# A change to a kernel

A Trainium2 kernel in Tile for eight cores. Each change is traced through the code before it is run; then its result is given, and at the end why.

## The inputs

From the reference program:

~~~python
D_MODEL = 1024
BATCH = 1
SEQ = 2048
DEPTH = 1
DEC_BATCH = 1
DEC_SEQ = 256
PAST_LEN = 128
MIX_WIDTH = D_MODEL
MLA_HEADS = 8
QK_NOPE_DIM = 64
QK_ROPE_DIM = 32
V_HEAD_DIM = 64
Q_LORA_RANK = 256
KV_LORA_RANK = 128
KV_A_DIM = KV_LORA_RANK + QK_ROPE_DIM
QK_HEAD_DIM = QK_NOPE_DIM + QK_ROPE_DIM
MLA_WIDTH = MLA_HEADS * V_HEAD_DIM
ROPE_THETA = 10000.0
Q_BLOCK = 128
SSD_HEADS = 8
SSD_HEAD_DIM = 64
SSD_WIDTH = SSD_HEADS * SSD_HEAD_DIM
SSD_GROUPS = 2
HEADS_PER_GROUP = SSD_HEADS // SSD_GROUPS
D_STATE = 128
D_CONV = 5
CHUNK = 128
CONV_DIM = SSD_WIDTH + 2 * SSD_GROUPS * D_STATE
D_IN_PROJ = Q_LORA_RANK + KV_A_DIM + SSD_WIDTH + CONV_DIM + 2 * SSD_HEADS
IN_SPLITS = [Q_LORA_RANK,
             Q_LORA_RANK + KV_A_DIM,
             Q_LORA_RANK + KV_A_DIM + SSD_WIDTH,
             Q_LORA_RANK + KV_A_DIM + SSD_WIDTH + CONV_DIM]
D_FF = -(-8 * D_MODEL // (3 * 256)) * 256
EPS = 1e-6
kernel_name = 'hymba_mla_ssd_bidir_encoder'
~~~

## The kernel

This version passes the check below. Parts that the changes do not touch are left out, as marked.

~~~python
import random
import ml_dtypes
import numpy as np
import concourse.bass as bass
import concourse.tile as tile
from concourse import mybir
from concourse.libnrt import PhysicalAddress
from concourse.replica_groups import crosses_d2d, dma_engine_bitmask_d2d, logical_to_physical_core_id
F32, BF, FH = mybir.dt.float32, mybir.dt.bfloat16, mybir.dt.float16
AF, ALU, AX = mybir.ActivationFunctionType, mybir.AluOpType, mybir.AxisListType
GROUPS = [list(range(8))]
EPS = 1e-6
NT = 296
SEGS = ((2, 0, 256), (262, 256, 32))
GU0 = (9, 9, 9, 11, 13, 13, 13, 13, 15, 17, 17)
TOK = ((0, 2, 128), (1, 130, 128), (2, 262, 32))
def input_shard_spec():
    return {}
def _core_table():
    pos = np.arange(2048, dtype=np.float32)
    inv = np.float32(10000.0) ** (-np.arange(0, 32, 2, dtype=np.float32) / np.float32(32))
    ang = pos[:, None] * inv[None, :].astype(np.float32)
# ... lines 23 to 26 left out
    for c in range(8):
        cols = np.concatenate([np.arange(256 * c, 256 * c + 256), np.arange(32 * c, 32 * c + 32)])
        out[c, :, 0:288] = np.tile(c32[:, cols], (4, 1))
        out[c, :, 288:576] = np.tile(s32[:, cols], (4, 1))
# ... lines 31 to 36 left out
def _phys(logical, node):
    return PhysicalAddress.from_phys(logical_to_physical_core_id(logical, node), node_id=node)
def _engines(a, b):
    return dma_engine_bitmask_d2d() if crosses_d2d(a.pnc, b.pnc) else 0xFFFF
def _masks():
    s = np.arange(128)[:, None]
    l = np.arange(128)[None, :]
    up, lo, one = (l >= s).astype(np.float32), (l <= s).astype(np.float32), np.ones((128, 128), np.float32)
    return np.concatenate([up, one, lo, up, one, lo], 1).astype(ml_dtypes.bfloat16)
class Packer:
    def __init__(self):
        self.items = []
    def add(self, name, nbytes, t0, t1):
        self.items.append([name, (nbytes + 31) // 32 * 32, t0, t1, None])
    def _place(self, order):
        placed = []
        for it in order:
            cand = sorted({0} | {p[4] + p[1] for p in placed})
            for off in cand:
                if all(p[3] <= it[2] or it[3] <= p[2] or off + it[1] <= p[4] or p[4] + p[1] <= off for p in placed):
                    it[4] = off
                    break
            placed.append(it)
        return max(p[4] + p[1] for p in placed), {p[0]: p[4] for p in placed}
    def pack(self):
        rng = random.Random(7)
        best = None
        for t in range(400):
            e, w = rng.uniform(0.2, 2.0), rng.uniform(0.0, 0.6)
            order = sorted(self.items, key=lambda i: (-(i[1] * (i[3] - i[2]) ** e) * (1 + w * (rng.random() if t else 0)), i[0]))
            r = self._place(order)
            if best is None or r[0] < best[0]:
                best = r
        self.total = best[0]
        return best[1]
def kernel(tc, ins, outs, dbg=None):
    nc = tc.nc
    pe, act, dve, pool = nc.tensor, nc.scalar, nc.vector, nc.gpsimd
    P = Packer()
    for name, nb, t0, t1 in (
# ... lines 77 to 82 left out
        ("r1", 2 * 576, 2, 3), ("r2", 2 * 576, 2, 3), ("dtr", 1152, 3, 4), ("dt1", 1152, 3, 4), ("dA", 1152, 3, 4), ("Pm", 1152, 3, 4), ("Ar", 1152, 3, 4),
        ("xb", 3 * 608, 2, 8.2), ("u", 3 * 608, 2, 8.2), ("th", 3 * 608, 2, 8.2), ("tz", 2 * 2048, 8.3, 8.6), ("st2", 288 * 4, 3, 5), ("stc", 3 * 128 * 4, 3, 9),
# ... lines 85 to 88 left out
        ("pT", 2 * 4096, 4, 17), ("osb", 2 * 1024, 4, 18), ("osbs", 1024, 8, 11), ("y", 2 * 2048, 9, 13), ("mn", 3 * 1024, 9, 18), ("junkm", 2 * 1024, 9, 24),
        ("w_out", 8 * 1024 * 2, 9, 18), ("mixT", 8 * 288 * 2, 9, 18), ("xn2", 2 * 2048, 9, 18),
        ("ds", 1024, 9, 24), ("x1", 3 * 1024 * 4, 9, 24), ("h2A", 8 * 160 * 2, 9, 19), ("h2B", 8 * 128 * 2, 9, 23), ("actA", 22 * 160 * 2, 9, 24), ("actB", 22 * 128 * 2, 19, 24),
        ("sg", 3 * 320, 9, 23), ("su", 3 * 320, 9, 23), ("yo", 2 * 2048, 21, 24), ("g00", 8 * 1024 * 2, 21, 24), ("g20", 8 * 1024 * 2, 22, 24), *((f"g1{q}", 8 * 256 * 2, 23, 24) for q in range(4)),
        *((f"gu{p}", 2 * 8 * 256 * 2, GU0[p], 21 if p < 6 else 23) for p in range(11)),
        *((f"wd{p}", 2 * 1024 * 2, 18, 24) for p in range(11)),
    ):
        P.add(name, nb, t0, t1)
    offs = P.pack()
    tab_d = nc.inline_tensor(_core_table(), name="core_table")
    msk_d = nc.inline_tensor(_masks(), name="mask_table")
    scr = nc.dram_tensor("scr_rows", [16, 288], F32)
# ... lines 101 to 108 left out
    ):
        def T(name, shape, dt, bufs=1):
            return big.tile(shape, dt, name=name, tag=name, offset=offs[name], bufs=bufs)
        def PA(shape, dt=F32, name="pa"):
            return psA.tile(shape, dt, name=name, tag="A")
        def PB(shape, dt=F32, name="pb"):
            return psB.tile(shape, dt, name=name, tag="B")
        def PF(shape, dt=F32, name="pf"):
            return psF.tile(shape, dt, name=name, tag="F")
        def PC(shape, dt=F32, name="pc"):
            return psC.tile(shape, dt, name=name, tag=name)
        pid = nc.sync.partition_id()
# ... lines 121 to 128 left out
        epsc = cst.tile([128, 1], F32, name="epsc")
        dve.memset(epsc[:], EPS)
        warm = cst.tile([128, 1], F32, name="warm")
# ... lines 132 to 135 left out
        idn = cst.tile([128, 128], FH, name="idn")
        dve.memset(idn[:], 1.0)
        pool.affine_select(idn[:], idn[:], pattern=[[-1, 128]], compare_op=ALU.is_equal, fill=0.0, base=0, channel_multiplier=1)
        veca = cst.tile([8, 128], BF, name="veca")
        nc.gpsimd.dma_start(out=veca[:], in_=ins["attn_norm_g"][0].rearrange("(k p) -> k p", p=128))
        vec = cst.tile([77, 128], BF, name="vec")
        dve.memset(vec[:], 0.0)
        def vrow(src, r0, n):
            nc.gpsimd.dma_start(out=vec[r0:r0 + n, :], in_=src.rearrange("(k p) -> k p", p=128))
# ... lines 145 to 151 left out
        vec2 = cst.tile([16, 128], BF, name="vec2")
# ... lines 153 to 165 left out
        dsk = cst.tile([128, 8], BF, name="dsk")
# ... lines 167 to 170 left out
        gfin = cst.tile([128, 1024], BF, name="gfin")
        nc.sync.dma_start(out=gfin[:], in_=ins["final_norm_g"][:].partition_broadcast(128))
        idb = cst.tile([128, 128], BF, name="idb")
        dve.tensor_copy(idb[:], idn[:])
        idf = cst.tile([128, 128], F32, name="idf")
        dve.tensor_copy(idf[:], idn[:])
        ones = cst.tile([128, 128], BF, name="ones")
        dve.memset(ones[:], 1.0)
        mhalf = cst.tile([128, 1], F32, name="mhalf")
        dve.memset(mhalf[:], -0.5)
        onesf = cst.tile([40, 288], F32, name="onesf")
        dve.memset(onesf[:], 1.0)
        def rstd_col(ss, n, rows, name):
            r = tmp.tile([128, 1], F32, name=name, tag="rstdc", bufs=4)
            pool.tensor_scalar(out=r[0:rows], in0=ss[0:rows], scalar1=1.0 / n, scalar2=EPS, op0=ALU.mult, op1=ALU.add)
            pool.tensor_tensor(out=r[0:rows], in0=r[0:rows], in1=mhalf[0:rows], op=ALU.pow)
            return r
        K = [T(f"K{p}", [128, 8, 2, 288], FH) for p in range(4)]
        for p in range(4):
            pool.memset(K[p][96:128].rearrange("p r h f -> p (r h f)").bitcast(F32), 0.0)
        V = T("V", [128, 8, 2, 8, 65], FH)
# ... lines 192 to 200 left out
        g_attn = cst.tile([128, 8], F32, name="g_attn")
        xn = T("xn", [128, 3, 1024], FH)
        rows3 = (128, 128, 66)
        for i in (0, 1, 2):
            n = rows3[i]
            ss = tmp.tile([128, 1], F32, name="ssx", tag="ssx", bufs=4)
# ... lines 207 to 211 left out
            r = tmp.tile([128, 1], F32, name="rx", tag="rx", bufs=3)
# ... lines 213 to 220 left out
        for q, (k0, nk) in enumerate(((0, 3), (3, 3), (6, 2))):
# ... lines 222 to 252 left out
        pool.tensor_copy(wdt[:, :, 32:40], w_in[:, :, 1960:1968])
        def inproj(ps, lhs):
            for k in range(8):
                pe.matmul(ps, lhs(k), hT[:, k, :], start=(k == 0), stop=(k == 7))
        def rms_T(plist, n, gcols, outs_, name):
# ... lines 258 to 266 left out
            rs = tmp.tile([128, 3], F32, name="rs" + name, bufs=1)
# ... lines 268 to 293 left out
        cols = cst.tile([128, 77], F32, name="cols")
        dve.tensor_copy(cols[:], pvc[:, 0:77])
        g_kv = cols[:, 8:9]
        cb, dtbc, alog = cols[:, 27:35], cols[0:40, 75:76], cols[0:40, 76:77]
        g_q = cst.tile([128, 2], F32, name="g_q")
# ... lines 299 to 323 left out
        with tc.collective(replica_groups=GROUPS, shared_outs=[k[0:97] for k in K] + [V[:], Vs[:]], sems=6) as cc:
# ... lines 325 to 330 left out
            for q, t in enumerate([k[0:97] for k in K] + [V[:], Vs[:]]):
                cc.wait_inc(sm[q], inc[q], acquire=[t])
        dg = T("dg", [128, 8, 5, 128], BF)
        cwv = cols[:, 35:75].rearrange("p (t j) -> p j t", j=8)
        for j in (0, 4, 5, 1, 2, 3, 6, 7):
            pool.tensor_tensor(out=dg[:, j], in0=idb[:].unsqueeze(1).to_broadcast([128, 5, 128]), in1=cwv[:, j].unsqueeze(2).to_broadcast([128, 5, 128]), op=ALU.mult)
        cbh = cst.tile([128, 8], F32, name="cbh")
# ... lines 338 to 359 left out
        pool.memset(qaug[96:128].rearrange("p h f -> p (h f)").bitcast(F32), 0.0)
        pdt = PF([40, NT], F32, "pdt")
        inproj(pdt[:], lambda k: wdt[:, k, :])
        for j in range(4):
            ps = PF([128, 288], F32, "pqn")
# ... lines 365 to 368 left out
        for i in range(2):
# ... lines 370 to 377 left out
            dve.tensor_tensor(out=r1[:], in0=pr[:], in1=tab[:, 0:288], op=ALU.mult)
            dve.tensor_tensor(out=r2[:], in0=pw[:], in1=tab[:, 288:576], op=ALU.mult)
            for j in range(4):
                q = slice(32 * j, 32 * j + 32)
                dve.tensor_tensor(out=qaug[64:96, 4 * i + j], in0=r1[q], in1=r2[q], op=ALU.add)
        st2 = T("st2", [128, 288], F32)
        dve.memset(st2[:], 0.0)
        dtr = T("dtr", [40, 288], F32)
        ea = cst.tile([40, 1], F32, name="ea")
        for a, b, w in SEGS:
            dve.tensor_scalar(out=dtr[:, b:b + w], in0=pdt[:, a:a + w], scalar1=dtbc, scalar2=None, op0=ALU.add)
        dt1 = T("dt1", [40, 288], F32)
        act.activation(dt1[:], dtr[:], AF.Abs)
        dve.scalar_tensor_tensor(out=ea[:], in0=dtr[:, 0:1], scalar=0.0, in1=alog, op0=ALU.mult, op1=ALU.add)
        act.activation(ea[:], ea[:], AF.Exp)
        act.activation(dt1[:], dt1[:], AF.Exp, scale=-1.0)
        act.activation(dt1[:], dt1[:], AF.Ln, bias=1.0)
        dve.scalar_tensor_tensor(out=st2[0:40], in0=dtr[:], scalar=0.0, in1=dt1[:], op0=ALU.max, op1=ALU.add)
        dA = T("dA", [40, 288], F32)
        dve.tensor_scalar(out=dA[:], in0=st2[0:40], scalar1=ea[:], scalar2=-1.0, op0=ALU.mult, op1=ALU.mult)
        Pm = T("Pm", [40, 288], F32)
        for b, w in ((0, 256), (256, 32)):
            dve.tensor_tensor_scan(out=Pm[:, b:b + w], data0=onesf[:, b:b + w], data1=dA[:, b:b + w], initial=0.0, op0=ALU.mult, op1=ALU.add)
        Ar = T("Ar", [40, 288], F32)
# ... lines 402 to 409 left out
        stc = T("stc", [128, 3, 128], F32)
# ... lines 411 to 415 left out
        pAs = cst.tile([128, 3, 8], F32, name="pAs")
# ... lines 417 to 419 left out
        onesq = cst.tile([40, 128], F32, name="onesq")
        dve.memset(onesq[:], 1.0)
        tdg = cst.tile([40, 2, 64], F32, name="tdg")
# ... lines 423 to 427 left out
        tot = tmp.tile([128, 2, 2, 8], F32, name="tot", bufs=1)
        dve.tensor_copy(tot[:], ptot[:].rearrange("p s (d r) -> p s d r", d=2)[:, :, :, 0:8])
        E = (T("E0", [128, 8, 384], BF), T("E1", [128, 8, 384], BF), T("Es", [32, 8, 64], BF))
# ... lines 431 to 445 left out
        cols2 = cst.tile([128, 16], F32, name="cols2")
        dve.tensor_copy(cols2[:], pv2[:])
        g_ssd, g_mla, g_ffn = cols2[:, 0:4], cols2[:, 4:8], cols2[:, 8:16]
        msk = cst.tile([128, 768], BF, name="msk")
        nc.sync.dma_start(out=msk[:], in_=msk_d[:, :])
        XT = ((0, 0, 128), (1, 128, 128), (2, 260, 32))
# ... lines 452 to 456 left out
        def states_a():
# ... lines 458 to 463 left out
            wend = tmp.tile([128, 3, 2, 8], F32, name="wend", bufs=1)
# ... lines 465 to 469 left out
            dec = tmp.tile([128, 2, 2, 8], F32, name="dec", bufs=1)
# ... lines 471 to 478 left out
        def states_b():
# ... lines 480 to 489 left out
            with tc.collective(replica_groups=GROUPS, shared_outs=[recv1[:]], sems=1) as cc:
                (s0,) = cc.sems
                i0 = cc.remote_dma_broadcast_einops(recv1[:], send1[:], remote_sem=s0, rearrange="R p S f -> S p R f")
                cc.wait_inc(s0, i0, acquire=[recv1[:]])
        def chain():
            rdec = recv1[:].bitcast(F32)
            for q in range(4):
                c0 = 64 * q
                if q % 2 == 0:
                    dve.memset(send2[:, 0, c0:c0 + 64], 0.0)
                    for c in range(7):
                        dve.scalar_tensor_tensor(out=send2[:, c + 1, c0:c0 + 64], in0=send2[:, c, c0:c0 + 64], scalar=rdec[:, c, 128 + q:129 + q], in1=recv1[:, c, c0:c0 + 64], op0=ALU.mult, op1=ALU.add)
                else:
                    dve.memset(send2[:, 7, c0:c0 + 64], 0.0)
                    for c in range(7, 0, -1):
                        dve.scalar_tensor_tensor(out=send2[:, c - 1, c0:c0 + 64], in0=send2[:, c, c0:c0 + 64], scalar=rdec[:, c, 128 + q:129 + q], in1=recv1[:, c, c0:c0 + 64], op0=ALU.mult, op1=ALU.add)
            with tc.collective(replica_groups=GROUPS, shared_outs=[recv2[:]], sems=1) as cc:
                (s0,) = cc.sems
                i0 = cc.remote_dma_broadcast_einops(recv2[:], send2[:], remote_sem=s0, rearrange="R p S f -> S p R f")
                cc.wait_inc(s0, i0, acquire=[recv2[:]])
        zs = T("zs", [128, 3, 512], BF)
        def zproj(q):
            i, a, n = TOK[q]
            ps = PF([128, 512], F32, "pz")
            for k in range(8):
                pe.matmul(ps[0:n], hT[:, k, a:a + n], w_in[:, k, 416:928], start=(k == 0), stop=(k == 7))
            tz = T("tz", [128, 512], F32, 2)
            act.activation(tz[0:n], ps[0:n], AF.Tanh, scale=0.5)
            dve.scalar_tensor_tensor(out=zs[0:n, i], in0=tz[0:n], scalar=1.0, in1=ps[0:n], op0=ALU.add, op1=ALU.mult)
        xwd = T("xwd", [128, 3, 2, 512], BF)
        xd = T("xd", [128, 3, 512], BF)
        dskf = cst.tile([128, 8], F32, name="dskf")
        pool.tensor_copy(dskf[:], dsk[:])
        eA = cst.tile([128, 3, 2, 8], F32, name="eA")
        def xscale():
            for i, a, n in XT:
                act.activation(eA[0:n, i], stv[0:n, i, 1, :, 0:8], AF.Exp, scale=-1.0)
            for i, a, n in XT:
                x3 = xtm[0:n, i, 0:512].rearrange("p (h c) -> p h c", c=64)
                for d in range(2):
                    pool.tensor_tensor(out=xwd[0:n, i, d].rearrange("p (h c) -> p h c", c=64), in0=x3, in1=stv[0:n, i, 0, d, 0:8].unsqueeze(2).to_broadcast([n, 8, 64]), op=ALU.mult)
                pool.tensor_tensor(out=xd[0:n, i].rearrange("p (h c) -> p h c", c=64), in0=x3, in1=dskf[0:n].unsqueeze(2).to_broadcast([n, 8, 64]), op=ALU.mult)
        CBm = T("CBm", [128, 2 * 2 * 384 + 128], BF)
        CB = (CBm[:, 0:768].rearrange("p (g l) -> p g l", g=2), CBm[:, 768:1536].rearrange("p (g l) -> p g l", g=2), CBm[0:32, 1536:1664].rearrange("p (g l) -> p g l", g=2))
        DL = (((0, 256, 0), (0, 128, 256)), ((128, 128, 0), (0, 256, 128)), ((256, 32, 0), (256, 32, 32)))
        def ssd_cb(i, g):
            _, a, n = XT[i]
            la, lw = (0, 256) if i < 2 else (260, 32)
            ps = PF([128, 256], F32, "pcb")
            pe.matmul(ps[0:n, 0:lw], xcT[:, 4 + g, a:a + n], xcT[:, 6 + g, la:la + lw], start=True, stop=True)
            for d, (l0, w, e0) in enumerate(DL[i]):
                p0 = l0 if i < 2 else 0
                mm = msk[0:n, 384 * i + e0:384 * i + e0 + w] if i < 2 else msk[0:32, 256 * d:256 * d + 32]
                dve.tensor_tensor(out=CB[i][0:n, g, e0:e0 + w], in0=ps[0:n, p0:p0 + w], in1=mm, op=ALU.mult)
        def ssd_mul(i, g):
            n = XT[i][2]
            sl = E[i][0:n, 4 * g:4 * g + 4]
            dve.tensor_tensor(out=sl, in0=sl, in1=CB[i][0:n, g].unsqueeze(1).to_broadcast([n, 4, 384 if i < 2 else 64]), op=ALU.mult)
        mixT = T("mixT", [128, 8, 288], FH)
        def mix_a(src, i, n):
            ss = tmp.tile([128, 1], F32, name="ssm", tag="ssm", bufs=4)
            junk = T("junkm", [128, 512], BF, 2)
            act.activation(junk[0:n], src[0:n], AF.Square, accum_out=ss[0:n])
            r = rstd_col(ss, 512, n, "rm")
            mn = T("mn", [128, 512], FH, 3)
            dve.tensor_scalar(out=mn[0:n], in0=src[0:n], scalar1=r[0:n], scalar2=None, op0=ALU.mult)
            return mn
        def mix_b(mn, i, n, base, gcol, P=None):
            b = (0, 128, 256)[i]
            ps = (P or PF)([128, 4, 128], FH, "pmx")
            for j in range(4):
                pe.transpose(ps[:, j, 0:n], mn[0:n, 128 * j:128 * j + 128], idn[0:n, 0:n])
            for j in range(4):
                if j % 2:
                    act.activation(mixT[:, base + j, b:b + n], ps[:, j, 0:n], AF.Copy, scale=gcol[:, j:j + 1])
                else:
                    dve.tensor_scalar(out=mixT[:, base + j, b:b + n], in0=ps[:, j, 0:n], scalar1=gcol[:, j:j + 1], scalar2=None, op0=ALU.mult)
        def ssd_y(i):
            a, n = XT[i][1], XT[i][2]
            b = (0, 128, 256)[i]
# ... lines 570 to 596 left out
        osb = {}
        def attn_s1(i, h):
            q0 = 128 * i
            m4 = tmp.tile([128, 4], F32, name="m4", tag="m4", bufs=4)
            for j in range(4):
                ps = PA([128, 512], F32, "ps1")
                pe.matmul(ps[:], qaug[:, h, q0:q0 + 128], K[h // 2][:, 2 * j:2 * j + 2, h % 2, 0:256], start=True, stop=True)
                dve.reduce_max(m4[:, j:j + 1], ps[:], axis=AX.X)
            nm = tmp.tile([128, 1], FH, name="nm", tag="nm", bufs=4)
            dve.tensor_reduce(out=nm[:], in_=m4[:], axis=AX.X, op=ALU.max, negate=True)
            pt = PC([128, 128], F32, "pnm")
            pe.matmul(pt[96:97, :], nm[:], idn[:], start=True, stop=True)
            act.activation(qaug[96:97, h, q0:q0 + 128], pt[96:97, :], AF.Copy)
        def attn_st(i, h):
            q0 = 128 * i
            pT = T("pT", [128, 16, 128], FH, 2)
            for j in range(4):
                ps = PB([128, 4, 128], F32, "pst4")
                for t in range(4):
                    kt = 4 * j + t
                    pe.matmul(ps[:, t], K[h // 2][:, kt // 2, h % 2, 128 * (kt % 2):128 * (kt % 2) + 128], qaug[:, h, q0:q0 + 128], start=True, stop=True)
                act.activation(pT[:, 4 * j:4 * j + 4], ps[:], AF.Exp)
            return pT
        def attn_pv(i, h, pT):
            po = PC([128, 65], F32, "po")
            for kt in range(16):
                pe.matmul(po[:], pT[:, kt], V[:, kt // 2, kt % 2, h], start=(kt == 0), stop=(kt == 15))
            ri = tmp.tile([128, 1], F32, name="ri", tag="ri", bufs=4)
            dve.reciprocal(ri[:], po[:, 64:65])
            act.activation(osb[i][:, 64 * h:64 * h + 64], po[:, 0:64], AF.Copy, scale=ri[:])
        def attn_sample_s1():
            osb[2] = T("osbs", [32, 512], FH)
            nm = tmp.tile([128, 2], FH, name="nms", bufs=1)
            for g in range(2):
                ps = PF([128, 8, 32], F32, "ps1s")
                for j in range(4):
                    h = 4 * g + j
                    pe.matmul(ps[32 * j:32 * j + 32], qaug[:, h, 256:288], K[h // 2][:, :, h % 2, 256:288], start=True, stop=True, tile_position=(0, 32 * j))
                dve.tensor_reduce(out=nm[:, g:g + 1], in_=ps[:].rearrange("p a b -> p (a b)"), axis=AX.X, op=ALU.max, negate=True)
                pt = PC([128, 128], F32, "pnm")
                pe.matmul(pt[96:97, :], nm[:, g:g + 1], idn[:], start=True, stop=True)
                act.activation(qaug[96:97, 4 * g:4 * g + 4, 256:288], pt[96:97, :].rearrange("p (a b) -> p a b", a=4), AF.Copy)
        def attn_sample_h(h0):
            ps = PF([32, 2, 8, 32], F32, "psts")
            for j in range(2):
                for r in range(8):
                    pe.matmul(ps[:, j, r], K[h0 // 2][:, r, j, 256:288], qaug[:, h0 + j, 256:288], start=True, stop=True)
            pT = tmp.tile([32, 2, 8, 32], FH, name="pTs", tag="pTs", bufs=2)
            act.activation(pT[:], ps[:], AF.Exp)
            po = PF([32, 2, 65], F32, "pos")
            for j in range(2):
                for r in range(8):
                    pe.matmul(po[:, j], pT[:, j, r], Vs[:, r, h0 + j], start=(r == 0), stop=(r == 7))
            ri = tmp.tile([32, 2], F32, name="ris", tag="ris", bufs=2)
            dve.reciprocal(ri[:], po[:, :, 64])
            dve.tensor_tensor(out=osb[2][:, 64 * h0:64 * h0 + 128].rearrange("p (j c) -> p j c", c=64), in0=po[:, :, 0:64], in1=ri[:].unsqueeze(2).to_broadcast([32, 2, 64]), op=ALU.mult)
        def attn_prompt(i, fill):
            osb[i] = T("osb", [128, 512], FH, 2)
            if i == 0:
                attn_s1(0, 0)
                attn_s1(0, 1)
            for h in range(8):
                pT = attn_st(i, h)
                nx = 8 * i + h + 2
                if nx < 16:
                    attn_s1(nx // 8, nx % 8)
                attn_pv(i, h, pT)
                fill[h]()
        def feat_major(lhs, rhs, nk, name):
            pf = PF([128, 8, 32], F32, name)
            for m in range(8):
                for k in range(nk):
                    pe.matmul(pf[:, m], lhs(k, m), rhs(k), start=(k == 0), stop=(k == nk - 1))
            ds = T("ds", [128, 8, 32], F32)
            dve.tensor_copy(ds[:], pf[:])
            return ds
        def back(ds, c):
            ps = PF([128, 512], F32, "pback")
            for m in range(4):
                pe.transpose(ps[0:32, 128 * m:128 * m + 128], ds[:, 4 * c + m], idf[:])
            return ps
        def out_a(i, P=None):
            P = P or PF
            n = (128, 128, 32)[i]
            b = (0, 128, 256)[i]
            ss = tmp.tile([128, 2], F32, name="ss2", tag="ss2", bufs=4)
            if i == 2:
                ds = feat_major(lambda k, m: w_out[:, k, 128 * m:128 * m + 128], lambda k: mixT[:, k, 256:288], 8, "pwos")
            for c in range(2):
                if i == 2:
                    ps = back(ds, c)
                else:
                    ps = P([128, 512], F32, "pwo")
                    for k in range(8):
                        pe.matmul(ps[0:n], mixT[:, k, b:b + n], w_out[:, k, 512 * c:512 * c + 512], start=(k == 0), stop=(k == 7))
                xr = x1[0:n, i, 512 * c:512 * c + 512]
                dve.tensor_tensor(out=xr, in0=ps[0:n], in1=xr, op=ALU.add)
                junk = T("junkm", [128, 512], BF, 2)
                act.activation(junk[0:n], xr, AF.Square, accum_out=ss[0:n, c:c + 1])
            st = tmp.tile([128, 1], F32, name="st2c", tag="st2c", bufs=4)
            pool.tensor_tensor(out=st[0:n], in0=ss[0:n, 0:1], in1=ss[0:n, 1:2], op=ALU.add)
            r = rstd_col(st, 1024, n, "r2")
            xn2 = T("xn2", [128, 1024], FH, 2)
            dve.tensor_scalar(out=xn2[0:n], in0=x1[0:n, i], scalar1=r[0:n], scalar2=None, op0=ALU.mult)
            return xn2
        def out_b(i, xn2, P=None):
            n = (128, 128, 32)[i]
            dst = h2["B"] if i == 1 else h2["A"]
            b2 = 128 if i == 2 else 0
            ps = (P or PF)([128, 8, 128], FH, "ph2")
            for k in range(8):
                pe.transpose(ps[:, k, 0:n], xn2[0:n, 128 * k:128 * k + 128], idn[0:n, 0:n])
            for k in range(8):
                if k % 2:
                    act.activation(dst[:, k, b2:b2 + n], ps[:, k, 0:n], AF.Copy, scale=g_ffn[:, k:k + 1])
                else:
                    dve.tensor_scalar(out=dst[:, k, b2:b2 + n], in0=ps[:, k, 0:n], scalar1=g_ffn[:, k:k + 1], scalar2=None, op0=ALU.mult)
# ... lines 714 to 716 left out
        gu, wd = [], []
        def load_gu(p):
            t = T(f"gu{p}", [128, 2, 8, 256], BF)
            for u, v in enumerate((wg_v, wu_v)):
                nc.sync.dma_start(out=t[:, u], in_=v[:, :, 256 * p:256 * p + 256])
            gu.append(t)
        def load_wd(p):
            t = T(f"wd{p}", [128, 2, 1024], BF)
            nc.sync.dma_start(out=t[:], in_=wd_v[:, 2 * p:2 * p + 2])
            wd.append(t)
        def gate_up(blk, at, f0, f1):
            n = 160 if blk == "A" else 128
            for f in range(f0, f1):
                ps = PF([128, 2, n], F32, "pgu")
                c = 128 * (f % 2)
                for u in range(2):
                    for k in range(8):
                        pe.matmul(ps[:, u], gu[f // 2][:, u, k, c:c + 128], h2[blk][:, k, :], start=(k == 0), stop=(k == 7))
                sg = T("sg", [128, 160], BF, 3)
                act.activation(sg[:, 0:n], ps[:, 0], AF.Tanh, scale=0.5)
                su = T("su", [128, 160], BF, 3)
                dve.scalar_tensor_tensor(out=su[:, 0:n], in0=sg[:, 0:n], scalar=1.0, in1=ps[:, 0], op0=ALU.add, op1=ALU.mult)
                dve.scalar_tensor_tensor(out=at[:, f], in0=su[:, 0:n], scalar=0.5, in1=ps[:, 1], op0=ALU.mult, op1=ALU.mult)
        def down(i, at, c0):
            n = (128, 128, 32)[i]
            ss = tmp.tile([128, 2], F32, name="ss3", tag="ss3", bufs=4)
            if i == 2:
                ds = feat_major(lambda f, m: wd[f // 2][:, f % 2, 128 * m:128 * m + 128], lambda f: at[:, f, c0:c0 + 32], 22, "pdns")
            for c in range(2):
                if i == 2:
                    ps = back(ds, c)
                else:
                    ps = (PA if c else PB)([128, 512], F32, "pdn")
                    for f in range(22):
                        pe.matmul(ps[0:n], at[:, f, c0:c0 + n], wd[f // 2][:, f % 2, 512 * c:512 * c + 512], start=(f == 0), stop=(f == 21))
                dve.tensor_tensor(out=x1[0:n, i, 512 * c:512 * c + 512], in0=ps[0:n], in1=x1[0:n, i, 512 * c:512 * c + 512], op=ALU.add)
                junk = T("junkm", [128, 512], BF, 2)
                act.activation(junk[0:n], x1[0:n, i, 512 * c:512 * c + 512], AF.Square, accum_out=ss[0:n, c:c + 1])
            y = T("yo", [128, 1024], BF, 2)
            st = tmp.tile([128, 1], F32, name="st3", tag="st3", bufs=4)
            if i == 1:
                dve.tensor_tensor(out=st[0:n], in0=ss[0:n, 0:1], in1=ss[0:n, 1:2], op=ALU.add)
                r = tmp.tile([128, 1], F32, name="r3", bufs=1)
                act.activation(r[0:n], st[0:n], AF.Sqrt, scale=1.0 / 1024, bias=epsc[0:n])
                dve.reciprocal(r[0:n], r[0:n])
            else:
                pool.tensor_tensor(out=st[0:n], in0=ss[0:n, 0:1], in1=ss[0:n, 1:2], op=ALU.add)
                r = rstd_col(st, 1024, n, "r3")
            parts = 4 if i == 1 else 1
            w = 1024 // parts
            for q in range(parts):
                c = slice(w * q, w * q + w)
                dve.scalar_tensor_tensor(out=y[0:n, c], in0=x1[0:n, i, c], scalar=r[0:n], in1=gfin[0:n, c], op0=ALU.mult, op1=ALU.mult)
            gts = [T(f"g{i}{q}", [n, 8, w], BF) for q in range(parts)]
            if i == 1:
                for g in gts:
                    pool.memset(g[:].rearrange("p r f -> p (r f)").bitcast(F32), 0.0)
            with tc.collective(replica_groups=GROUPS, shared_outs=[g[:] for g in gts], sems=parts) as cc:
                sm = cc.sems
                if i != 1:
                    inc = cc.remote_dma_broadcast_einops(gts[0][:], y[0:n], remote_sem=sm[0], repeat="R p f -> S p R f")
                    cc.wait_inc(sm[0], inc, acquire=[gts[0][:]])
                else:
                    for arm in tc.SwitchCoreId([mybir.EngineType.Pool], n=512):
                        rank, node = arm.logical % 8, arm.node_id_4
                        root = _phys(arm.logical - rank, node)
                        if rank:
                            for q in range(parts):
                                cc.remote_dma(gts[q][:, rank], y[:, w * q:w * q + w], remote_sem=sm[q], pid=root.pnc, routing_id=root.rid, dma_engine_mask=_engines(arm.pa, root))
                        else:
                            cc.wait_entry_barrier(synchronizes=[g[:] for g in gts])
                            inc = sum(_engines(_phys(arm.logical + s, node), root).bit_count() for s in range(1, 8))
                            for q in range(parts):
                                cc.wait_inc(sm[q], inc, acquire=[gts[q][:]])
            if i == 2:
                dst = outs[1][0].rearrange("(r p) f -> p r f", p=32)
            else:
                dst = outs[0][0].rearrange("(r i p) f -> i p r f", i=2, p=128)[i]
            if i != 1:
                nc.sync.dma_start(out=dst, in_=gts[0][:])
            else:
                nc.sync.dma_start(out=dst[:, 0], in_=y[:])
                for q in range(parts):
                    nc.sync.dma_start(out=dst[:, 1:8, w * q:w * q + w], in_=gts[q][:, 1:8])
        h2 = {"A": T("h2A", [128, 8, 160], FH), "B": T("h2B", [128, 8, 128], FH)}
        def ssd_in(i):
            for g in range(2):
                ssd_cb(i, g)
                ssd_mul(i, g)
        def es(i, d):
            for g in range(2):
                ssd_e(i, d, g)
        def loads(st):
            for p in range(11):
                if GU0[p] == st:
                    load_gu(p)
        R = {}
        def keep(k, f, *a):
            R[k] = f(*a)
        for j in (5, 1):
            xbc(j, PA, PB)
        attn_prompt(0, (
# ... lines 819 to 821 left out
            lambda: (attn_sample_s1(), zproj(1), attn_sample_h(0), es(1, 0)),
            lambda: (attn_sample_h(2), chain(), attn_sample_h(4), es(1, 1)),
            lambda: (zproj(2), attn_sample_h(6), es(2, 0), es(2, 1)),
            lambda: ssd_in(0),
            lambda: (ssd_in(2), ssd_in(1)),
        ))
        w_out = T("w_out", [128, 8, 1024], BF)
        nc.sync.dma_start(out=w_out[:], in_=ins["w_out"][0].rearrange("(k p) f -> p k f", p=128))
        loads(9)
        x1 = T("x1", [128, 3, 1024], F32)
        for i in range(2):
            nc.gpsimd.dma_start(out=x1[:, i], in_=xp[bass.ds(pidg * 256 + 128 * i, 128), :])
        nc.gpsimd.dma_start(out=x1[0:32, 2], in_=xs_[bass.ds(pidg * 32, 32), :])
        actA = T("actA", [128, 22, 160], BF)
        attn_prompt(1, (
            lambda: (loads(10), keep("s2", ssd_y, 2), keep("m2", mix_a, osb[2], 2, 32), keep("m0", mix_a, osb[0], 0, 128)),
            lambda: (loads(11), keep("s0", ssd_y, 0), mix_b(R["m2"], 2, 32, 0, g_mla), mix_b(R["s2"], 2, 32, 4, g_ssd), mix_b(R["m0"], 0, 128, 0, g_mla)),
            lambda: (loads(12), keep("s1", ssd_y, 1), keep("x2", out_a, 2), mix_b(R["s0"], 0, 128, 4, g_ssd)),
            lambda: (loads(13), keep("x0", out_a, 0), mix_b(R["s1"], 1, 128, 4, g_ssd), out_b(2, R["x2"])),
            lambda: (loads(14), out_b(0, R["x0"])),
            lambda: (loads(15), gate_up("A", actA, 0, 2)),
            lambda: (loads(16), gate_up("A", actA, 2, 4)),
            lambda: (loads(17), gate_up("A", actA, 4, 6)),
        ))
        keep("m1", mix_a, osb[1], 1, 128)
        mix_b(R["m1"], 1, 128, 0, g_mla, PA)
        gate_up("A", actA, 6, 9)
        keep("x1", out_a, 1, PB)
        gate_up("A", actA, 9, 14)
        out_b(1, R["x1"], PA)
        for p in range(11):
            load_wd(p)
        gate_up("A", actA, 14, 22)
        actB = T("actB", [128, 22, 128], BF)
        gate_up("B", actB, 0, 12)
        down(0, actA, 0)
        gate_up("B", actB, 12, 22)
        down(2, actA, 128)
        warm2 = cst.tile([128, 1], F32, name="warm2")
        act.activation(warm2[:], actB[:, 21, 0:1], AF.Sqrt, scale=0.0, bias=epsc[:])
        down(1, actB, 0)
~~~

## The check

Each version is built for the chip and then run in the instruction-level simulator with its race detector on. The run must end, and the outputs must be finite and agree with the reference within bounds. A version can fail by a data race, a semaphore race, a deadlock, NaN or inf, wrong values, a read of memory that it has not written, or a refusal by the build. The simulator fills memory that was never written with NaN and refuses most reads of bytes that still belong to an earlier tile. Tile gives a tile its slot at its first write; tiles of one tag take their slots in the order in which the code first writes them, while other ready work may be reordered; a deadlock over slots is found when the kernel is built.

## Change 1, to the kernel above

~~~diff
--- before.py
+++ after.py
@@ -80,16 +80,16 @@
         ("ksrc", 8 * 288 * 2, 0, 7), ("vsrc", 2 * 520 * 2, 0, 7), ("vsrcs", 520 * 2, 0, 7), ("qaug", 8 * 288 * 2, 2, 17),
         *((f"K{p}", 2 * 8 * 288 * 2, 0, 11 + 2 * p) for p in range(4)), ("V", 8 * 2 * 520 * 2, 1, 17), ("Vs", 8 * 520 * 2, 1, 8.6),
         ("sq", 2 * 608, 1, 3), ("gsb", 2 * 1152, 1, 3), ("dia", 2 * 768, 1, 3), ("ckvn", 576, 1, 2), ("t1", 576, 1, 2), ("t2", 576, 1, 2), ("qn0", 576, 1, 3), ("qn1", 576, 1, 3),
-        ("r1", 2 * 576, 2, 3), ("r2", 2 * 576, 2, 3), ("dtr", 1152, 3, 4), ("dt1", 1152, 3, 4), ("dA", 1152, 3, 4), ("Pm", 1152, 3, 4), ("Ar", 1152, 3, 4),
-        ("xb", 3 * 608, 2, 8.2), ("u", 3 * 608, 2, 8.2), ("th", 3 * 608, 2, 8.2), ("tz", 2 * 2048, 8.3, 8.6), ("st2", 288 * 4, 3, 5), ("stc", 3 * 128 * 4, 3, 9),
+        ("r1", 2 * 576, 2, 3), ("r2", 2 * 576, 2, 3), ("dtr", 1152, 2, 4), ("dt1", 1152, 2, 4), ("dA", 1152, 2, 4), ("Pm", 1152, 2, 4), ("Ar", 1152, 2, 4),
+        ("xb", 3 * 608, 2, 8.2), ("u", 3 * 608, 2, 8.2), ("th", 3 * 608, 2, 8.2), ("tz", 2 * 2048, 8.3, 8.6), ("st2", 288 * 4, 2, 5), ("stc", 3 * 128 * 4, 3, 9),
         ("xcT", 8 * 292 * 2, 2, 13), ("zs", 3 * 512 * 2, 8.3, 13), ("xtm", 3 * 768 * 2, 8.2, 8.3), ("Dt", 2 * 4 * 128 * 4, 8, 8.6),
         ("Abc", 16 * 288 * 4, 3, 8.6), ("xwe", 3 * 2 * 512 * 2, 8.2, 8.3), ("xwd", 3 * 2 * 512 * 2, 8.2, 13), ("xd", 3 * 512 * 2, 8.2, 13),
         ("E0", 8 * 384 * 2, 8, 13), ("E1", 8 * 384 * 2, 8, 13), ("Es", 8 * 64 * 2, 8, 13), ("CBm", 2 * 2 * 384 * 2 + 2 * 64 * 2, 8.6, 9),
         ("send1", 8 * 264 * 2, 8.2, 8.5), ("recv1", 8 * 264 * 2, 8.2, 9), ("send2", 8 * 256 * 2, 8.4, 9), ("recv2", 8 * 256 * 2, 8.2, 13), ("yt", 2 * 2 * 1024, 9, 13),
-        ("pT", 2 * 4096, 4, 17), ("osb", 2 * 1024, 4, 18), ("osbs", 1024, 8, 11), ("y", 2 * 2048, 9, 13), ("mn", 3 * 1024, 9, 18), ("junkm", 2 * 1024, 9, 24),
-        ("w_out", 8 * 1024 * 2, 9, 18), ("mixT", 8 * 288 * 2, 9, 18), ("xn2", 2 * 2048, 9, 18),
-        ("ds", 1024, 9, 24), ("x1", 3 * 1024 * 4, 9, 24), ("h2A", 8 * 160 * 2, 9, 19), ("h2B", 8 * 128 * 2, 9, 23), ("actA", 22 * 160 * 2, 9, 24), ("actB", 22 * 128 * 2, 19, 24),
-        ("sg", 3 * 320, 9, 23), ("su", 3 * 320, 9, 23), ("yo", 2 * 2048, 21, 24), ("g00", 8 * 1024 * 2, 21, 24), ("g20", 8 * 1024 * 2, 22, 24), *((f"g1{q}", 8 * 256 * 2, 23, 24) for q in range(4)),
+        ("pT", 2 * 4096, 4, 17), ("osb", 2 * 1024, 4, 18), ("osbs", 1024, 8, 13.5), ("y", 2 * 2048, 9, 13), ("mn", 3 * 1024, 9, 18), ("junkm", 2 * 1024, 9, 24),
+        ("w_out", 8 * 1024 * 2, 9, 18.5), ("mixT", 8 * 288 * 2, 9, 18.5), ("xn2", 2 * 2048, 9, 19),
+        ("ds", 1024, 9, 24), ("x1", 3 * 1024 * 4, 9, 24), ("h2A", 8 * 128 * 2, 9, 19), ("h2B", 8 * 160 * 2, 9, 23), ("actA", 22 * 128 * 2, 9, 22), ("actB", 22 * 160 * 2, 19, 24),
+        ("sg", 3 * 320, 9, 23), ("su", 3 * 320, 9, 23), ("yo", 2 * 2048, 21, 24), ("g00", 8 * 1024 * 2, 21, 22.5), ("g20", 8 * 1024 * 2, 23, 24), ("xg", 2 * 4096, 23, 24), *((f"g1{q}", 8 * 256 * 2, 23, 24) for q in range(4)),
         *((f"gu{p}", 2 * 8 * 256 * 2, GU0[p], 21 if p < 6 else 23) for p in range(11)),
         *((f"wd{p}", 2 * 1024 * 2, 18, 24) for p in range(11)),
     ):
@@ -360,6 +360,18 @@
         pool.memset(qaug[96:128].rearrange("p h f -> p (h f)").bitcast(F32), 0.0)
         pdt = PF([40, NT], F32, "pdt")
         inproj(pdt[:], lambda k: wdt[:, k, :])
+        st2 = T("st2", [128, 288], F32)
+        dve.memset(st2[:], 0.0)
+        dtr = T("dtr", [40, 288], F32)
+        ea = cst.tile([40, 1], F32, name="ea")
+        for a, b, w in SEGS:
+            dve.tensor_scalar(out=dtr[:, b:b + w], in0=pdt[:, a:a + w], scalar1=dtbc, scalar2=None, op0=ALU.add)
+        dt1 = T("dt1", [40, 288], F32)
+        act.activation(dt1[:], dtr[:], AF.Abs)
+        dve.scalar_tensor_tensor(out=ea[:], in0=dtr[:, 0:1], scalar=0.0, in1=alog, op0=ALU.mult, op1=ALU.add)
+        act.activation(ea[:], ea[:], AF.Exp)
+        act.activation(dt1[:], dt1[:], AF.Exp, scale=-1.0)
+        act.activation(dt1[:], dt1[:], AF.Ln, bias=1.0)
         for j in range(4):
             ps = PF([128, 288], F32, "pqn")
             for k in range(2):
@@ -380,18 +392,6 @@
             for j in range(4):
                 q = slice(32 * j, 32 * j + 32)
                 dve.tensor_tensor(out=qaug[64:96, 4 * i + j], in0=r1[q], in1=r2[q], op=ALU.add)
-        st2 = T("st2", [128, 288], F32)
-        dve.memset(st2[:], 0.0)
-        dtr = T("dtr", [40, 288], F32)
-        ea = cst.tile([40, 1], F32, name="ea")
-        for a, b, w in SEGS:
-            dve.tensor_scalar(out=dtr[:, b:b + w], in0=pdt[:, a:a + w], scalar1=dtbc, scalar2=None, op0=ALU.add)
-        dt1 = T("dt1", [40, 288], F32)
-        act.activation(dt1[:], dtr[:], AF.Abs)
-        dve.scalar_tensor_tensor(out=ea[:], in0=dtr[:, 0:1], scalar=0.0, in1=alog, op0=ALU.mult, op1=ALU.add)
-        act.activation(ea[:], ea[:], AF.Exp)
-        act.activation(dt1[:], dt1[:], AF.Exp, scale=-1.0)
-        act.activation(dt1[:], dt1[:], AF.Ln, bias=1.0)
         dve.scalar_tensor_tensor(out=st2[0:40], in0=dtr[:], scalar=0.0, in1=dt1[:], op0=ALU.max, op1=ALU.add)
         dA = T("dA", [40, 288], F32)
         dve.tensor_scalar(out=dA[:], in0=st2[0:40], scalar1=ea[:], scalar2=-1.0, op0=ALU.mult, op1=ALU.mult)
@@ -662,29 +662,25 @@
                     attn_s1(nx // 8, nx % 8)
                 attn_pv(i, h, pT)
                 fill[h]()
-        def feat_major(lhs, rhs, nk, name):
-            pf = PF([128, 8, 32], F32, name)
-            for m in range(8):
+        def feat_major(c, lhs, rhs, nk, name):
+            pf = PF([128, 4, 32], F32, name)
+            for m in range(4):
                 for k in range(nk):
-                    pe.matmul(pf[:, m], lhs(k, m), rhs(k), start=(k == 0), stop=(k == nk - 1))
-            ds = T("ds", [128, 8, 32], F32)
+                    pe.matmul(pf[:, m], lhs(k, 4 * c + m), rhs(k), start=(k == 0), stop=(k == nk - 1))
+            ds = T("ds", [128, 4, 32], F32, 2)
             dve.tensor_copy(ds[:], pf[:])
-            return ds
-        def back(ds, c):
             ps = PF([128, 512], F32, "pback")
             for m in range(4):
-                pe.transpose(ps[0:32, 128 * m:128 * m + 128], ds[:, 4 * c + m], idf[:])
+                pe.transpose(ps[0:32, 128 * m:128 * m + 128], ds[:, m], idf[:])
             return ps
         def out_a(i, P=None):
             P = P or PF
             n = (128, 128, 32)[i]
             b = (0, 128, 256)[i]
             ss = tmp.tile([128, 2], F32, name="ss2", tag="ss2", bufs=4)
-            if i == 2:
-                ds = feat_major(lambda k, m: w_out[:, k, 128 * m:128 * m + 128], lambda k: mixT[:, k, 256:288], 8, "pwos")
             for c in range(2):
                 if i == 2:
-                    ps = back(ds, c)
+                    ps = feat_major(c, lambda k, m: w_out[:, k, 128 * m:128 * m + 128], lambda k: mixT[:, k, 256:288], 8, "pwos")
                 else:
                     ps = P([128, 512], F32, "pwo")
                     for k in range(8):
@@ -701,7 +697,7 @@
             return xn2
         def out_b(i, xn2, P=None):
             n = (128, 128, 32)[i]
-            dst = h2["B"] if i == 1 else h2["A"]
+            dst = h2["ABB"[i]]
             b2 = 128 if i == 2 else 0
             ps = (P or PF)([128, 8, 128], FH, "ph2")
             for k in range(8):
@@ -725,7 +721,7 @@
             nc.sync.dma_start(out=t[:], in_=wd_v[:, 2 * p:2 * p + 2])
             wd.append(t)
         def gate_up(blk, at, f0, f1):
-            n = 160 if blk == "A" else 128
+            n = 128 if blk == "A" else 160
             for f in range(f0, f1):
                 ps = PF([128, 2, n], F32, "pgu")
                 c = 128 * (f % 2)
@@ -737,43 +733,50 @@
                 su = T("su", [128, 160], BF, 3)
                 dve.scalar_tensor_tensor(out=su[:, 0:n], in0=sg[:, 0:n], scalar=1.0, in1=ps[:, 0], op0=ALU.add, op1=ALU.mult)
                 dve.scalar_tensor_tensor(out=at[:, f], in0=su[:, 0:n], scalar=0.5, in1=ps[:, 1], op0=ALU.mult, op1=ALU.mult)
-        def down(i, at, c0):
+        def down(i, at):
             n = (128, 128, 32)[i]
             ss = tmp.tile([128, 2], F32, name="ss3", tag="ss3", bufs=4)
-            if i == 2:
-                ds = feat_major(lambda f, m: wd[f // 2][:, f % 2, 128 * m:128 * m + 128], lambda f: at[:, f, c0:c0 + 32], 22, "pdns")
             for c in range(2):
                 if i == 2:
-                    ps = back(ds, c)
+                    ps = feat_major(c, lambda f, m: wd[f // 2][:, f % 2, 128 * m:128 * m + 128], lambda f: at[:, f, 128:160], 22, "pdns")
                 else:
                     ps = (PA if c else PB)([128, 512], F32, "pdn")
                     for f in range(22):
-                        pe.matmul(ps[0:n], at[:, f, c0:c0 + n], wd[f // 2][:, f % 2, 512 * c:512 * c + 512], start=(f == 0), stop=(f == 21))
+                        pe.matmul(ps[0:n], at[:, f, 0:128], wd[f // 2][:, f % 2, 512 * c:512 * c + 512], start=(f == 0), stop=(f == 21))
                 dve.tensor_tensor(out=x1[0:n, i, 512 * c:512 * c + 512], in0=ps[0:n], in1=x1[0:n, i, 512 * c:512 * c + 512], op=ALU.add)
                 junk = T("junkm", [128, 512], BF, 2)
                 act.activation(junk[0:n], x1[0:n, i, 512 * c:512 * c + 512], AF.Square, accum_out=ss[0:n, c:c + 1])
+                if i:
+                    if c == 0:
+                        xg = T("xg", [128, 1024], F32, 2)
+                        b0 = tmp.tile([128, 1], F32, name="b0", tag="b0", bufs=2)
+                        dve.tensor_scalar(out=b0[0:n], in0=ss[0:n, 0:1], scalar1=1.0 / 1024, scalar2=EPS, op0=ALU.mult, op1=ALU.add)
+                    dve.tensor_tensor(out=xg[0:n, 512 * c:512 * c + 512], in0=x1[0:n, i, 512 * c:512 * c + 512], in1=gfin[0:n, 512 * c:512 * c + 512], op=ALU.mult)
             y = T("yo", [128, 1024], BF, 2)
-            st = tmp.tile([128, 1], F32, name="st3", tag="st3", bufs=4)
-            if i == 1:
-                dve.tensor_tensor(out=st[0:n], in0=ss[0:n, 0:1], in1=ss[0:n, 1:2], op=ALU.add)
-                r = tmp.tile([128, 1], F32, name="r3", bufs=1)
-                act.activation(r[0:n], st[0:n], AF.Sqrt, scale=1.0 / 1024, bias=epsc[0:n])
+            parts = 4 if i == 1 else 1
+            w = 1024 // parts
+            if i:
+                r = tmp.tile([128, 1], F32, name="r3", tag="r3", bufs=2)
+                act.activation(r[0:n], ss[0:n, 1:2], AF.Sqrt, scale=1.0 / 1024, bias=b0[0:n])
                 dve.reciprocal(r[0:n], r[0:n])
+                for q in range(4):
+                    c = slice(256 * q, 256 * q + 256)
+                    if q % 2:
+                        act.activation(y[0:n, c], xg[0:n, c], AF.Copy, scale=r[0:n])
+                    else:
+                        dve.tensor_scalar(out=y[0:n, c], in0=xg[0:n, c], scalar1=r[0:n], scalar2=None, op0=ALU.mult)
             else:
+                st = tmp.tile([128, 1], F32, name="st3", tag="st3", bufs=4)
                 pool.tensor_tensor(out=st[0:n], in0=ss[0:n, 0:1], in1=ss[0:n, 1:2], op=ALU.add)
                 r = rstd_col(st, 1024, n, "r3")
-            parts = 4 if i == 1 else 1
-            w = 1024 // parts
-            for q in range(parts):
-                c = slice(w * q, w * q + w)
-                dve.scalar_tensor_tensor(out=y[0:n, c], in0=x1[0:n, i, c], scalar=r[0:n], in1=gfin[0:n, c], op0=ALU.mult, op1=ALU.mult)
+                dve.scalar_tensor_tensor(out=y[0:n], in0=x1[0:n, i], scalar=r[0:n], in1=gfin[0:n], op0=ALU.mult, op1=ALU.mult)
             gts = [T(f"g{i}{q}", [n, 8, w], BF) for q in range(parts)]
-            if i == 1:
+            if i:
                 for g in gts:
                     pool.memset(g[:].rearrange("p r f -> p (r f)").bitcast(F32), 0.0)
             with tc.collective(replica_groups=GROUPS, shared_outs=[g[:] for g in gts], sems=parts) as cc:
                 sm = cc.sems
-                if i != 1:
+                if i == 0:
                     inc = cc.remote_dma_broadcast_einops(gts[0][:], y[0:n], remote_sem=sm[0], repeat="R p f -> S p R f")
                     cc.wait_inc(sm[0], inc, acquire=[gts[0][:]])
                 else:
@@ -782,7 +785,7 @@
                         root = _phys(arm.logical - rank, node)
                         if rank:
                             for q in range(parts):
-                                cc.remote_dma(gts[q][:, rank], y[:, w * q:w * q + w], remote_sem=sm[q], pid=root.pnc, routing_id=root.rid, dma_engine_mask=_engines(arm.pa, root))
+                                cc.remote_dma(gts[q][:, rank], y[0:n, w * q:w * q + w], remote_sem=sm[q], pid=root.pnc, routing_id=root.rid, dma_engine_mask=_engines(arm.pa, root))
                         else:
                             cc.wait_entry_barrier(synchronizes=[g[:] for g in gts])
                             inc = sum(_engines(_phys(arm.logical + s, node), root).bit_count() for s in range(1, 8))
@@ -792,13 +795,13 @@
                 dst = outs[1][0].rearrange("(r p) f -> p r f", p=32)
             else:
                 dst = outs[0][0].rearrange("(r i p) f -> i p r f", i=2, p=128)[i]
-            if i != 1:
+            if i == 0:
                 nc.sync.dma_start(out=dst, in_=gts[0][:])
             else:
-                nc.sync.dma_start(out=dst[:, 0], in_=y[:])
+                nc.sync.dma_start(out=dst[:, 0], in_=y[0:n])
                 for q in range(parts):
                     nc.sync.dma_start(out=dst[:, 1:8, w * q:w * q + w], in_=gts[q][:, 1:8])
-        h2 = {"A": T("h2A", [128, 8, 160], FH), "B": T("h2B", [128, 8, 128], FH)}
+        h2 = {"A": T("h2A", [128, 8, 128], FH), "B": T("h2B", [128, 8, 160], FH)}
         def ssd_in(i):
             for g in range(2):
                 ssd_cb(i, g)
@@ -823,7 +826,7 @@
             lambda: (attn_sample_h(2), chain(), attn_sample_h(4), es(1, 1)),
             lambda: (zproj(2), attn_sample_h(6), es(2, 0), es(2, 1)),
             lambda: ssd_in(0),
-            lambda: (ssd_in(2), ssd_in(1)),
+            lambda: (ssd_in(1), ssd_in(2)),
         ))
         w_out = T("w_out", [128, 8, 1024], BF)
         nc.sync.dma_start(out=w_out[:], in_=ins["w_out"][0].rearrange("(k p) f -> p k f", p=128))
@@ -832,31 +835,33 @@
         for i in range(2):
             nc.gpsimd.dma_start(out=x1[:, i], in_=xp[bass.ds(pidg * 256 + 128 * i, 128), :])
         nc.gpsimd.dma_start(out=x1[0:32, 2], in_=xs_[bass.ds(pidg * 32, 32), :])
-        actA = T("actA", [128, 22, 160], BF)
+        actA = T("actA", [128, 22, 128], BF)
         attn_prompt(1, (
-            lambda: (loads(10), keep("s2", ssd_y, 2), keep("m2", mix_a, osb[2], 2, 32), keep("m0", mix_a, osb[0], 0, 128)),
-            lambda: (loads(11), keep("s0", ssd_y, 0), mix_b(R["m2"], 2, 32, 0, g_mla), mix_b(R["s2"], 2, 32, 4, g_ssd), mix_b(R["m0"], 0, 128, 0, g_mla)),
-            lambda: (loads(12), keep("s1", ssd_y, 1), keep("x2", out_a, 2), mix_b(R["s0"], 0, 128, 4, g_ssd)),
-            lambda: (loads(13), keep("x0", out_a, 0), mix_b(R["s1"], 1, 128, 4, g_ssd), out_b(2, R["x2"])),
-            lambda: (loads(14), out_b(0, R["x0"])),
-            lambda: (loads(15), gate_up("A", actA, 0, 2)),
-            lambda: (loads(16), gate_up("A", actA, 2, 4)),
-            lambda: (loads(17), gate_up("A", actA, 4, 6)),
+            lambda: (loads(10), keep("s0", ssd_y, 0), keep("m0", mix_a, osb[0], 0, 128)),
+            lambda: (loads(11), keep("s1", ssd_y, 1), mix_b(R["m0"], 0, 128, 0, g_mla), mix_b(R["s0"], 0, 128, 4, g_ssd)),
+            lambda: (loads(12), keep("x0", out_a, 0), keep("s2", ssd_y, 2), mix_b(R["s1"], 1, 128, 4, g_ssd)),
+            lambda: (loads(13), out_b(0, R["x0"]), keep("m2", mix_a, osb[2], 2, 32), mix_b(R["s2"], 2, 32, 4, g_ssd)),
+            lambda: (loads(14), mix_b(R["m2"], 2, 32, 0, g_mla), gate_up("A", actA, 0, 2)),
+            lambda: (loads(15), gate_up("A", actA, 2, 4)),
+            lambda: (loads(16), gate_up("A", actA, 4, 6)),
+            lambda: (loads(17), gate_up("A", actA, 6, 8)),
         ))
         keep("m1", mix_a, osb[1], 1, 128)
         mix_b(R["m1"], 1, 128, 0, g_mla, PA)
-        gate_up("A", actA, 6, 9)
+        gate_up("A", actA, 8, 11)
         keep("x1", out_a, 1, PB)
-        gate_up("A", actA, 9, 14)
+        gate_up("A", actA, 11, 16)
         out_b(1, R["x1"], PA)
         for p in range(11):
             load_wd(p)
-        gate_up("A", actA, 14, 22)
-        actB = T("actB", [128, 22, 128], BF)
+        keep("x2", out_a, 2)
+        gate_up("A", actA, 16, 22)
+        out_b(2, R["x2"], PA)
+        actB = T("actB", [128, 22, 160], BF)
         gate_up("B", actB, 0, 12)
-        down(0, actA, 0)
+        down(0, actA)
         gate_up("B", actB, 12, 22)
-        down(2, actA, 128)
         warm2 = cst.tile([128, 1], F32, name="warm2")
         act.activation(warm2[:], actB[:, 21, 0:1], AF.Sqrt, scale=0.0, bias=epsc[:])
-        down(1, actB, 0)
+        down(1, actB)
+        down(2, actB)
~~~

### Trace

1. Hunks in order.
 - Packer: dtr, dt1, dA, Pm, Ar, st2 start at 2; osbs ends 13.5; w_out and mixT end 18.5; xn2 ends 19; h2A/h2B and actA/actB swap widths; actA ends 22; g00 ends 22.5; g20 starts 23; xg (2 × 4096 bytes) is new.
 - The st2/dtr/dt1/ea block moves ahead of the query projection.
 - feat_major absorbs back and works per half; ds becomes [128,4,32] with two slots.
 - out_b sends block 2 to h2B columns 128 to 160; gate_up widths swap.
 - down gets xg, b0, a Sqrt path for i = 1 and 2, and root-only gathering for i = 2.
 - ssd_in order, the fills of the second prompt and the tail order change; down(2) runs last.

2. Do the moved decay lines read anything unwritten? `pdt` is written by `inproj(pdt[:], ...)` just above; `dtbc` and `alog` are views of `cols`, copied earlier. SEGS covers columns 0..255 and 256..287, so the `Abs` over all 288 of dtr reads written bytes. `st2[0:40]` is still written after `Ln`, and its memset stays before. At phase 2 these buffers may take the bytes of ckvn, t1, t2, which end at 2, while qn0, r1, r2 and sq overlap them in lifetime and so are placed apart. Releasing pdt earlier only shortens its hold on tag F. Closed.

3. SBUF space. Old phase 9 to 11, from the printed entries: K 36864, V 16640, qaug 4608, xcT 4672, zs 3072, xwd 6144, xd 3072, E 13312, recv2 4096, yt 4096, pT 8192, osb 2048, osbs 1024, y 4096, mn 3072, junkm 2048, w_out 16384, mixT 4608, xn2 4096, ds 1024, x1 12288, h2 4608, actA 7040, sg and su 1920, gu0..2 24576. Sum 193600.
 After the change actA is 5632, so 192192. New phase 18 to 18.5: wd 45056, w_out 16384, mixT 4608, x1 12288, gu 90112, h2 4608, actA 5632, ds 1024, junkm 2048, sg and su 1920, xn2 4096, sum 187776. That stays below the old peak. Phase 23: wd 45056, x1 12288, actB 7040, yo 4096, g20 16384, xg 8192, g1 16384, ds and junkm 3072, sum 112512. The lower bound does not grow; fragmentation in the seeded packing cannot be formed by hand, and entries on lines 77 to 79 are left out. Small residual risk.

4. Are lifetimes honoured by the new order? loads(13) runs in fill 3, after `attn_st(1,3)`, the last use of K1. All ssd_y calls come before it: 0 in fill 0, 1 in fill 1, 2 in fill 2. osbs is read by `keep("m2", ...)` after loads(13), which its new end 13.5 allows; the next loads into fresh bytes are at 15. w_out and mixT are read by `out_a, 2` after load_wd, before actB at 19. xn2's last read, out_b(2), is also before actB. actA's last read is down(0), before xg and g1 at 23. h2A ends with gate_up("A", 16, 22). All hold.

5. Tag mn, three slots, assuming ssd_y returns one mn tile (its lines are left out): first written in the order s0, m0, s1, s2, m2, m1. s0 and m0 are last read in fill 1, s1 in fill 2; each reuse has its reader earlier in code, so no slot cycle. xn2: x0, x1, then x2 on x0's slot, read by out_b(0) in fill 3. yo: y0, y1, then y2 on y0's slot, whose broadcast and wait precede.

6. Is mixT complete before each out_a? Block 0: m0 and s0 in fill 1, out_a(0) in fill 2. Block 1: s1 in fill 2, m1 after the loop, then out_a(1). Block 2: s2 in fill 3, m2 in fill 4, out_a(2) after load_wd. h2B columns 0..127 come from out_b(1) and 128..159 from out_b(2), both before `gate_up("B", actB, 0, 12)`. gate_up("A", 6, 8) needs gu3, loaded in fill 1; 8 to 11 needs gu4 and gu5 (fill 3); 16 to 22 needs gu8 to gu10 (fills 5 and 7).

7. feat_major: for c = 0, m = 0..3, each group of nk matmuls finishes before the next `start`. The Trainium skill's PSUM page says the start clears written-bits over the bank, not data, so finished columns survive. c = 1 reads weights 128·(4+m), up to column 1024. pf is 512 bytes, ps 2048 bytes, each one bank. ds has two slots of 512 bytes, 1024 as packed. The transpose takes [128,32] to ps[0:32, 128 columns]. gate_up("B") uses 2·160·4 = 1280 bytes, inside a bank.

8. The norm: b0 = ss0/1024 + EPS; r = Sqrt(ss1/1024 + b0), then reciprocal; equal to the old formula. xg is written for c = 0 and c = 1, and y = xg·r in four slices of 256, all 1024 columns. The scale and bias are [n,1] columns, legal on ScalarE. For i = 2, n = 32 and every operand is sliced 0:n. y0's path still uses `rstd_col`. b0 is created at c = 0 and read after c = 1.

9. Root gather for i = 2: parts 1, w 1024, g20 is [32,8,1024], zeroed by `pool.memset` on every core, so the output DMA on a non-root core reads finite bytes. Does the increment total match? inc sums the engine mask's bit counts over seven senders. A [32,1024] source has 32 rows; by the skill's DMA page 16 engines divide 32 just as they divide 128, and SWDGE posts from all 16. Behaviour of remote_dma under the d2d mask is in unseen code, with no row-count term in the caller's formula. The root also writes dst[:,0] from y[0:32] and slices 1:8 from g20; shapes [32,1024] and [32,7,1024]. Non-root results are incomplete, but down(1) already leaves output 0 complete at rank 0 alone.

10. Can the two root switches deadlock on Pool? Non-root: arm 1 sends four parts and passes on; the root waits for them, then zeroes g20 and enters collective 2. No sender in arm 1 depends on collective 2, so the chain has no cycle. Bytes of g00 may go to xg, g1 or g20: their first writes follow g00's wait and output read, and remote writers meet the entry barrier that `cc.wait_entry_barrier(synchronizes=...)` waits on at the root.

11. warm2 reads actB[:,21,0:1], written by gate_up("B", 12, 22), with scale 0. The ssd_in order swap touches separate E and CBm columns.

12. No fault survives. The riskiest new access is the 32-row remote write into g20, closed by the memset, the entry barrier and `cc.wait_inc(sm[q], inc, acquire=[gts[q][:]])`. Remaining doubt lies in the packed total and the second switch. The forecast is a pass.

Verdict before the run: it passes the check (chance of passing: 80 in 100).

### Result

The version failed with a semaphore race.

~~~text
concourse.bass_interp.WorkerRaceCondition: Worker process crashed during simulation: 1 (exit code 1), 2 (exit code 1), 3 (exit code 1), 4 (exit code 1), 5 (exit code 1), 6 (exit code 1), 7 (exit code 1), 8 (exit code 1)
Worker 1 raised bass_rust.SemaphoreRace: Pool (I-3815) waits for semaphore $255 monotonic_255 >= 80, which can be met by core 6 (I-3796) (incremented it to 66), core 3 (I-3796) (incremented it to 68), core 7 (I-3796) (incremented it to 70), core 4 (I-3796) (incremented it to 72), core 2 (I-3796) (incremented it to 74), core 0 (I-3796) (incremented it to 76), core 1 (I-3796) (incremented it to 78), core 5 (I-3796) (incremented it to 80) and also by core 5 (I-3796) (incremented it to 80), core 4 (I-6130) (incremented it to 82), core 3 (I-6130) (incremented it to 84), core 7 (I-6130) (incremented [cut]
(The other workers' errors are in this exception's `raised`, and on stderr.)
~~~

## Trying a fix

Worker 1 reports that Pool wait I-3815 for count 80 can be met by I-3796, whose eight increments of 2 raise semaphore 255 from 64 to 80, and also by later I-6130 increments; the list is cut after core 3 reaches 84 and core 7 follows. With 16 per collective, 80 fits the entry barrier of the fifth, `down(1)`, and I-6130 likely signals the sixth, `down(2)`. In `down(1)` only rank 0 receives data, so core 4 learns neither that another sender passed its barrier nor that every fifth signal reached it. The new tail puts `down(2)` behind this gather, formerly last. A repair needs an all-core exchange between them, or no later barrier. One collective for both keeps the block order and both root gathers; `down(0)` remains a broadcast.

~~~diff
--- before.py
+++ after.py
@@ -772,34 +772,34 @@
                 dve.scalar_tensor_tensor(out=y[0:n], in0=x1[0:n, i], scalar=r[0:n], in1=gfin[0:n], op0=ALU.mult, op1=ALU.mult)
             gts = [T(f"g{i}{q}", [n, 8, w], BF) for q in range(parts)]
-            if i:
-                for g in gts:
-                    pool.memset(g[:].rearrange("p r f -> p (r f)").bitcast(F32), 0.0)
-            with tc.collective(replica_groups=GROUPS, shared_outs=[g[:] for g in gts], sems=parts) as cc:
-                sm = cc.sems
-                if i == 0:
-                    inc = cc.remote_dma_broadcast_einops(gts[0][:], y[0:n], remote_sem=sm[0], repeat="R p f -> S p R f")
-                    cc.wait_inc(sm[0], inc, acquire=[gts[0][:]])
-                else:
-                    for arm in tc.SwitchCoreId([mybir.EngineType.Pool], n=512):
-                        rank, node = arm.logical % 8, arm.node_id_4
-                        root = _phys(arm.logical - rank, node)
-                        if rank:
-                            for q in range(parts):
-                                cc.remote_dma(gts[q][:, rank], y[0:n, w * q:w * q + w], remote_sem=sm[q], pid=root.pnc, routing_id=root.rid, dma_engine_mask=_engines(arm.pa, root))
-                        else:
-                            cc.wait_entry_barrier(synchronizes=[g[:] for g in gts])
-                            inc = sum(_engines(_phys(arm.logical + s, node), root).bit_count() for s in range(1, 8))
-                            for q in range(parts):
-                                cc.wait_inc(sm[q], inc, acquire=[gts[q][:]])
             if i == 2:
                 dst = outs[1][0].rearrange("(r p) f -> p r f", p=32)
             else:
                 dst = outs[0][0].rearrange("(r i p) f -> i p r f", i=2, p=128)[i]
-            if i == 0:
-                nc.sync.dma_start(out=dst, in_=gts[0][:])
-            else:
-                nc.sync.dma_start(out=dst[:, 0], in_=y[0:n])
-                for q in range(parts):
-                    nc.sync.dma_start(out=dst[:, 1:8, w * q:w * q + w], in_=gts[q][:, 1:8])
+            if i:
+                for g in gts:
+                    pool.memset(g[:].rearrange("p r f -> p (r f)").bitcast(F32), 0.0)
+                return [(gts[q], y[0:n, w * q:w * q + w], dst[:, :, w * q:w * q + w]) for q in range(parts)]
+            with tc.collective(replica_groups=GROUPS, shared_outs=[gts[0][:]], sems=1) as cc:
+                sm = cc.sems
+                inc = cc.remote_dma_broadcast_einops(gts[0][:], y[0:n], remote_sem=sm[0], repeat="R p f -> S p R f")
+                cc.wait_inc(sm[0], inc, acquire=[gts[0][:]])
+            nc.sync.dma_start(out=dst, in_=gts[0][:])
+        def gather(jobs):
+            with tc.collective(replica_groups=GROUPS, shared_outs=[g[:] for g, _, _ in jobs], sems=len(jobs)) as cc:
+                sm = cc.sems
+                for arm in tc.SwitchCoreId([mybir.EngineType.Pool], n=512):
+                    rank, node = arm.logical % 8, arm.node_id_4
+                    root = _phys(arm.logical - rank, node)
+                    if rank:
+                        for q, (g, src, _) in enumerate(jobs):
+                            cc.remote_dma(g[:, rank], src, remote_sem=sm[q], pid=root.pnc, routing_id=root.rid, dma_engine_mask=_engines(arm.pa, root))
+                    else:
+                        cc.wait_entry_barrier(synchronizes=[g[:] for g, _, _ in jobs])
+                        inc = sum(_engines(_phys(arm.logical + s, node), root).bit_count() for s in range(1, 8))
+                        for q, (g, _, _) in enumerate(jobs):
+                            cc.wait_inc(sm[q], inc, acquire=[g[:]])
+            for g, src, d in jobs:
+                nc.sync.dma_start(out=d[:, 0], in_=src)
+                nc.sync.dma_start(out=d[:, 1:8], in_=g[:, 1:8])
         h2 = {"A": T("h2A", [128, 8, 128], FH), "B": T("h2B", [128, 8, 160], FH)}
         def ssd_in(i):
@@ -864,4 +864,4 @@
         warm2 = cst.tile([128, 1], F32, name="warm2")
         act.activation(warm2[:], actB[:, 21, 0:1], AF.Sqrt, scale=0.0, bias=epsc[:])
-        down(1, actB)
-        down(2, actB)
+        jobs = down(1, actB)
+        gather(jobs + down(2, actB))
~~~

The sixth barrier disappears, so its increments can no longer meet the wait for 80; the root gather is the last collective again. Its five semaphores are fewer than the six of the first collective. `yo` and `xg` have two slots each, and `g20` and the `g1` buffers already share a phase, so the packing is unchanged. The 32-row send, its announced count and a race hidden behind the first remain unproved, but the single gather keeps the earlier form. Chance of passing: 80 in 100.

The patched version passed the check.

The run confirms that one closing collective removes the reported race and that the five-part gather passes; the patched version was not run on a chip. It cures the fault. In exchange, block 1's sends now stand in the code after all of `down(2)`. "nor that every fifth signal reached it" fails if "it" is core 4, whose own wait shows that; arrival at the waiting peer is what stays unknown. "A repair needs" is too narrow: any order that puts the later signals after each peer's wait, or after the counted signals have reached that peer, would do.

## Why change 1 failed

For a wait for at least a count, an uncounted increment is safe when ordered after the wait or after the increments it counted; this rule is settled from the tools' source. A sixth signal follows its sender's own fifth wait, which orders it after neither at a waiting peer. Before the change one gather came last, so no entry signal followed it. On a chip this early release would be harmless (not run): a core signals again on Pool only after its own wait saw all eight, so every core had already declared its buffers ready.

The trace in hindsight. Step 10 went wrong. It asked about deadlock and about reused bytes, and not about the order of the entry signals: "Non-root: arm 1 sends four parts and passes on". Nothing checked whether the next collective's entry signals were ordered with the peers' waits of this one.

Step 10 also says that "the root waits for them, then zeroes g20 and enters collective 2". `cc.wait_inc` holds no engine by default, and the zeroing of g20 accesses none of the g1 buffers that it acquires, so for the zeroing that order does not exist as stated.

Step 12's "No fault survives" is false for the same reason: it relied on the entry barrier without testing the barrier's own semaphore across two collectives, although it kept a doubt about "the second switch". The 32-row write that it calls the riskiest access is not what the message reports, and the patched version keeps that write and passes. Step 9's increment formula is kept as well. The byte sums of step 3 recount correctly: 193600, 187776 and 112512. No second fault showed.

To carry over. When a change puts a collective after a gather in which non-root cores receive nothing, check that the next entry signals on the same semaphore are ordered after every peer's previous entry wait, or after the signals that this wait counts have reached that peer. Letting one last collective carry both gathers is one way to avoid the question.
